# A change to a kernel

A Trainium2 kernel in Tile. Each change is traced through the code before it is run; then its result is given, and at the end why.

## The inputs

From the reference program:

~~~python
D_MODEL = 1024
BATCH = 1
SEQ = 1024
DEPTH = 1
GRID_W = 64
CTX_LEN = 256
N_MIXERS = 2
N_HY_LAYERS = (DEPTH + N_MIXERS - 1) // N_MIXERS
N_ML_LAYERS = DEPTH // N_MIXERS
EPS = 1e-6
SHORT_W = 3
HY_EMB_BANDS = 16
HY_EMB_DIM = 1 + 2 * HY_EMB_BANDS
HY_FILTER_WIDTH = 64
HY_MAX_DECAY = math.log(1e-2) / 0.3
HY_MIN_DECAY = math.log(1e-2) / 1.5
ML_INNER = 2 * D_MODEL
ML_HEADS = 4
ML_HEAD_DIM = ML_INNER // ML_HEADS
ML_QKV_BLOCK = 4
ML_N_BLOCKS = ML_INNER // ML_QKV_BLOCK
ML_CHUNK = 128
ML_NORM_EPS = 1e-5
FFN_HIDDEN = 2816
kernel_name = 'hyena_mlstm_prefix_dit'
~~~

The reference program's inputs, by name, type and shape:

~~~text
x: float32 [1, 1024, 1024]
c: float32 [1, 1024]
ctx: float32 [1, 256, 1024]
c_ctx: float32 [1024]
mod_w: float32 [1, 1024, 6144]
mod_b: float32 [1, 6144]
norm_g: float32 [1, 2, 1024]
final_g: float32 [1024]
hy_w_in: float32 [1, 1024, 3072]
hy_b_in: float32 [1, 3072]
hy_sc_w: float32 [1, 3, 3072]
hy_sc_b: float32 [1, 3072]
hy_f_w1: float32 [1, 33, 64]
hy_f_b1: float32 [1, 64]
hy_f_w2: float32 [1, 64, 64]
hy_f_b2: float32 [1, 64]
hy_f_w3: float32 [1, 64, 64]
hy_f_b3: float32 [1, 64]
hy_f_wout: float32 [1, 64, 2048]
hy_freq: float32 [1, 64]
hy_bias: float32 [1, 1024]
hy_w_out: float32 [1, 1024, 1024]
hy_b_out: float32 [1, 1024]
ml_w_in: float32 [0, 1024, 4096]
ml_conv_w: float32 [0, 3, 2048]
ml_conv_b: float32 [0, 2048]
ml_wq: float32 [0, 512, 4, 4]
ml_wk: float32 [0, 512, 4, 4]
ml_wv: float32 [0, 512, 4, 4]
ml_w_gate: float32 [0, 6144, 16]
ml_b_gate: float32 [0, 16]
ml_norm_w: float32 [0, 2048]
ml_skip: float32 [0, 2048]
ml_w_down: float32 [0, 2048, 1024]
ffn_w_up: float32 [1, 1024, 5632]
ffn_conv_w: float32 [1, 3, 3, 2816]
ffn_conv_b: float32 [1, 2816]
ffn_w_down: float32 [1, 2816, 1024]
~~~

## The kernel

This version passes the check below. Parts that the changes do not touch are left out, as marked.

~~~python
import math
from contextlib import ExitStack
import numpy as np
import concourse.bass as bass
import concourse.tile as tile
from concourse import mybir
from concourse._compat import with_exitstack
F32 = mybir.dt.float32
F32R = mybir.dt.float32r
AF = mybir.ActivationFunctionType
ALU = mybir.AluOpType
PSUM = bass.MemoryType.PSUM
DRAM = bass.MemoryType.DRAM
L = 1024
D = 1024
NF = 2048
FH = 2816
NHT = FH // 128
KT = D // 128
EPS = 1e-6
MAGIC = 12582912.0
C1 = 6.28125
C2 = float(np.float32(2 * math.pi - C1))
PI_LO = 3.1415925
class Kern:
    def __init__(self, ctx, tc, a):
        self.ctx, self.tc, self.nc, self.a = ctx, tc, tc.nc, a
    def pool(self, name, **kw):
        return self.ctx.enter_context(self.tc.tile_pool(name=name, **kw))
    def mm3(self, out, lh, ll, rh, rl, start, stop):
        mm = self.nc.tensor.matmul
        mm(out=out, lhsT=lh, rhs=rh, start=start, stop=False)
        mm(out=out, lhsT=lh, rhs=rl, start=False, stop=False)
        mm(out=out, lhsT=ll, rhs=rh, start=False, stop=stop)
    def split(self, hi, lo, src):
        self.nc.scalar.activation(out=hi, in_=src, func=AF.Copy)
        self.nc.vector.tensor_tensor(out=lo, in0=src, in1=hi.bitcast(F32), op=ALU.subtract)
    def bank(self, tag, name):
        return self.ps.tile([128, 512], F32, tag=tag, name=name, bufs=4)
    def run(self):
# ... lines 41 to 48 left out
        with ExitStack() as s1:
            self.fp = s1.enter_context(tc.tile_pool(name="fp", bufs=2))
            s2 = s1.enter_context(ExitStack())
            self.sp = s2.enter_context(tc.tile_pool(name="sp", bufs=1))
            self.filter_loads()
# ... lines 54 to 57 left out
            self.hT = {}
            for ct in (8, 16):
                self.prefetch(self.a["hy_w_in"][ct], f"in{ct}")
            self.filter_late()
            self.first_norm(0)
            self.first_norm(1)
            self.pads = [self.xtile(i, [128, L + 2], f"pad{i}") for i in range(2)]
            for p in self.pads:
                nc.vector.memset(p[:, 0:1], 0.0)
                nc.vector.memset(p[:, L + 1:L + 2], 0.0)
            self.main = self.main_gen()
            self.weave(self.plan1())
            s2.close()
            self.np_ = s1.enter_context(tc.tile_pool(name="np", bufs=1))
            self.weave(self.plan2())
            self.qsplit()
        self.fp = None
        self.op = self.pool("op", bufs=1)
        self.outproj()
        self.ffn_up()
        self.ffn_down()
    def xtile(self, i, shape, name):
        return self.xp.tile(shape, F32, tag=f"x{i}", name=name)
    def weave(self, plan):
        for gens, nmain in plan:
            steps = sum(n for n, _ in gens)
            g = self.chain(gens)
            done = 0
            for m in range(nmain):
                next(self.main)
                want = steps * (m + 1) // nmain
                while done < want:
                    next(g)
                    done += 1
            for _ in g:
                pass
    def chain(self, gens):
        for n, g in gens:
            for _ in range(n):
                if next(g, None) is None:
                    break
                yield 1
    def seq(self, *gs):
        for g in gs:
            yield from g
    def both(self, g, h):
        while True:
            a, b = next(g, None), next(h, None)
            if a is None and b is None:
                return
            yield 1
    def plan1(self):
        return [([(35, self.both(self.kern_gen(), self.slow(2, self.seq(self.mod_gen(2), self.mod_gen(4)))))], 8)]
    def slow(self, n, g):
        for _ in g:
            for _ in range(n):
                yield 1
    def plan2(self):
        return [
            ([(34, self.both(self.kspec_gen(), self.slow(4, self.mod_gen(3)))), (11, self.zfft_a(0))], 4),
            ([(20, self.zfft_b(0))], 4),
            ([(11, self.zfft_a(1)), (20, self.zfft_b(1))], 5),
            ([(11, self.gate_gen(0))], 2),
            ([(11, self.gate_gen(1))], 1),
        ]
    def consts(self):
        nc, a, cp = self.nc, self.a, self.cp
        self.ones = cp.tile([128, 128], F32, name="ones")
        nc.vector.memset(self.ones, 1.0)
        self.cvec = self.vec("c", [128, KT], nc.sync)
        self.scl = cp.tile([128, KT], F32, name="scl")
        nc.scalar.activation(out=self.scl, in_=self.cvec, func=AF.Silu)
        self.mshift = {ch: cp.tile([128, KT], F32, name=f"mod{ch}") for ch in (0, 1, 3, 4)}
        self.invn = cp.tile([128, KT], F32, name="invn")
        dr = self.dr
        self.dk = dr.tile([16, 128, D], F32, name="dk")
        self.kd = dr.tile([16, 128, D], F32, name="kd")
        self.dz = [dr.tile([16, 128, 512], F32, name=f"dz{h}") for h in range(2)]
        self.dd = [dr.tile([16, 128, 512], F32, name=f"dd{h}") for h in range(2)]
        self.du = dr.tile([NHT, 128, L], F32, name="du")
        self.dg = [dr.tile([128, D], F32, name=f"dg{i}") for i in range(2)]
    def vec(self, name, shape, eng):
        t = self.cp.tile(shape, F32, name="v_" + name)
        eng.dma_start(out=t, in_=self.a[name])
        return t
    def more_consts(self):
        nc, a, cp = self.nc, self.a, self.cp
        self.ident = self.vec("eye", [128, 128], nc.scalar)
        self.modb = self.vec("mod_b", [128, 6, KT], nc.scalar)
        self.ng = self.vec("norm_g", [128, 2, KT], nc.scalar)
        self.b_in = self.vec("hy_b_in", [128, 24], nc.gpsimd)
        self.sc_w = self.vec("hy_sc_w", [128, 24, 3], nc.gpsimd)
# ... lines 150 to 152 left out
        self.aih = cp.tile([128, 64], F32R, name="aih")
        self.ail = cp.tile([128, 64], F32R, name="ail")
        nc.gpsimd.dma_start(out=self.aih, in_=a["k_ai"][0])
        nc.gpsimd.dma_start(out=self.ail, in_=a["k_ai"][1])
    def htile(self, k, th, hl, name, dt=F32R):
        return self.hp.tile([128, 512], dt, tag=f"h{hl}{k}_{th}", name=name)
    def ftile(self, tag, name, dt=F32, bufs=3):
        return self.fp.tile([128, 512], dt, tag=tag, name=name, bufs=bufs)
    def filter_loads(self):
        nc, a, sp = self.nc, self.a, self.sp
        fw = self.fp.tile([128, 512], F32, tag="az", name="fw", bufs=1)
        nc.vector.memset(fw, 0.0)
        self.fw = [fw[0:66 if i == 0 else 128, 128 * i:128 * i + 128] for i in range(3)]
        self.pos = [self.ftile("kii", f"pos{h}", bufs=2) for h in range(2)]
        self.fv = sp.tile([128, 4], F32, name="fv")
# ... lines 168 to 175 left out
    def filter_late(self):
        nc, a, sp = self.nc, self.a, self.sp
        wo = self.wp.tile([128, D], F32, tag="raw", name="wo", bufs=3)
        nc.sync.dma_start(out=wo[0:64], in_=a["hy_f_wout"][:, 0:D])
        nc.sync.dma_start(out=wo[64:128], in_=a["hy_f_wout"][:, D:2 * D])
        self.woh = sp.tile([128, D], F32R, name="woh")
        self.wol = sp.tile([128, D], F32R, name="wol")
# ... lines 183 to 185 left out
        self.delta = sp.tile([128, D], F32, name="delta")
        nc.sync.dma_start(out=self.delta, in_=a["k_delta"].broadcast_to([128, D]))
        self.tneg = sp.tile([128, 16], F32, name="tneg")
        nc.sync.dma_start(out=self.tneg, in_=a["k_tneg"])
        self.akh = sp.tile([128, 128], F32R, name="akh")
        self.akl = sp.tile([128, 128], F32R, name="akl")
        nc.gpsimd.dma_start(out=self.akh, in_=a["k_a"][0])
        nc.gpsimd.dma_start(out=self.akl, in_=a["k_a"][1])
    def filter_mlp(self):
        nc, a, sp = self.nc, self.a, self.sp
        fv = self.fv
        self.s_h = sp.tile([128, 16, 128], F32R, name="s_h")
        self.s_l = sp.tile([128, 16, 128], F32R, name="s_l")
        zero = sp.tile([64, 1024], F32, tag="kacc", name="zero")
# ... lines 200 to 204 left out
        fb = self.cp.tile([128, 3], F32, name="fb")
        nc.vector.tensor_scalar(out=fb, in0=fv[:, 0:3], scalar1=fv[:, 3:4], scalar2=None, op0=ALU.mult)
        cur = [self.pos[hf][0:66] for hf in range(2)]
        for ly, w in enumerate(self.fw):
            for hf in range(2):
                p = self.bank("ax", f"mlp{hf}{ly}")
                nc.tensor.matmul(out=p, lhsT=w, rhs=cur[hf], start=True, stop=True)
                pre = self.ftile("r", f"pre{hf}{ly}")
                nc.scalar.activation(out=pre, in_=p, func=AF.Identity, scale=fv[:, 3:4], bias=fb[:, ly:ly + 1])
                n = self.ftile("o", f"n{hf}{ly}")
                nc.vector.tensor_scalar(out=n, in0=pre, scalar1=1.0 / (2 * math.pi), scalar2=MAGIC, op0=ALU.mult, op1=ALU.add)
                nc.vector.tensor_scalar(out=n, in0=n, scalar1=MAGIC, scalar2=None, op0=ALU.subtract)
                for c in (C1, C2):
                    nc.vector.scalar_tensor_tensor(out=pre, in0=n, scalar=-c, in1=pre, op0=ALU.mult, op1=ALU.add)
                nc.vector.tensor_scalar(out=pre, in0=pre, scalar1=PI_LO, scalar2=-PI_LO, op0=ALU.min, op1=ALU.max)
                h = self.ftile("t1", f"hs{hf}{ly}", bufs=2)
                nc.scalar.activation(out=h, in_=pre, func=AF.Sin)
                cur[hf] = h
        for hf in range(2):
            hv = cur[hf].rearrange("p (n i s) -> p n i s", n=8, i=16)
            for g in range(2):
# ... lines 226 to 228 left out
                dl = self.s_l[pr, :, o:o + 32].rearrange("p i (n s) -> p n i s", n=8)
                nc.scalar.activation(out=dh, in_=hv[pr], func=AF.Copy)
                nc.vector.tensor_tensor(out=dl, in0=hv[pr], in1=dh.bitcast(F32), op=ALU.subtract)
    def mod_gen(self, ch):
        nc, a = self.nc, self.a
        acc = [self.ftile("kii", f"macc{ch}{h}", bufs=2) for h in range(2)] if self.fp else [self.op.tile([128, 512], F32, tag="ot", name=f"macc{ch}{h}", bufs=2) for h in range(2)]
        for kt in range(KT):
            w = self.wp.tile([128, D], F32, tag="raw", name=f"mw{ch}_{kt}", bufs=3)
            nc.sync.dma_start(out=w, in_=a["mod_w"][kt * 128:kt * 128 + 128, ch * D:ch * D + D])
            for h in range(2):
                wv = w[:, h * 512:h * 512 + 512]
                if kt == 0:
                    nc.vector.tensor_scalar(out=acc[h], in0=wv, scalar1=self.scl[:, 0:1], scalar2=None, op0=ALU.mult)
                else:
                    nc.vector.scalar_tensor_tensor(out=acc[h], in0=wv, scalar=self.scl[:, kt:kt + 1], in1=acc[h], op0=ALU.mult, op1=ALU.add)
            if kt == KT - 1:
                if ch in (3, 4):
                    p = self.bank("ax", f"mv{ch}")
                    for j in range(KT):
                        nc.tensor.matmul(out=p[:, j:j + 1], lhsT=acc[j // 4][:, j % 4 * 128:j % 4 * 128 + 128], rhs=self.ones[:, 0:1], start=True, stop=True)
                    self.mod_fin(ch, p)
                else:
                    self.mod_row(ch, acc)
            yield 1
    def mod_fin(self, ch, p):
        nc = self.nc
        t = self.mshift[ch]
        nc.vector.tensor_tensor(out=t, in0=p[:, 0:KT], in1=self.modb[:, ch], op=ALU.add)
        if ch in (1, 4):
            nc.vector.scalar_tensor_tensor(out=t, in0=t, scalar=1.0, in1=self.ng[:, ch // 4], op0=ALU.add, op1=ALU.mult)
    def mod_row(self, ch, acc):
        nc = self.nc
        for h in range(2):
            b = self.ftile("r", f"mrow{ch}{h}") if self.fp else self.op.tile([128, 512], F32, tag="nt", name=f"mrow{ch}{h}", bufs=2)
            nc.sync.dma_start(out=b[0:1], in_=self.a["mod_b_row"][:, ch * D + h * 512:ch * D + h * 512 + 512])
            nc.vector.tensor_tensor(out=acc[h][0:1], in0=acc[h][0:1], in1=b[0:1], op=ALU.add)
            p = self.bank("ax", f"mr{ch}{h}")
            nc.tensor.matmul(out=p, lhsT=self.ones, rhs=acc[h], start=True, stop=True)
            if ch == 5:
                nc.scalar.activation(out=self.g2[:, h * 512:h * 512 + 512], in_=p, func=AF.Copy)
                continue
            o = self.ftile("o", f"mro{ch}{h}")
            nc.scalar.activation(out=o, in_=p, func=AF.Copy)
            nc.sync.dma_start(out=self.dg[0][:, h * 512:h * 512 + 512], in_=o)
    def mods_start(self):
        nc, a = self.nc, self.a
        ND = 2
        for ch in (1, 0):
            ps = [self.bank("mm", f"ms{ch}{h}") for h in range(2)]
            acc = [self.ftile("hl"[h], f"msa{ch}{h}") for h in range(2)]
            for kt in range(KT):
                for h in range(2):
                    wv = self.msw[ch, kt, h]
                    if kt == 0:
                        nc.vector.tensor_scalar(out=acc[h], in0=wv, scalar1=self.scl[:, 0:1], scalar2=None, op0=ALU.mult)
                    elif kt < ND:
                        nc.vector.scalar_tensor_tensor(out=acc[h], in0=wv, scalar=self.scl[:, kt:kt + 1], in1=acc[h], op0=ALU.mult, op1=ALU.add)
                    else:
                        nc.tensor.matmul(out=ps[h][0:1], lhsT=self.scl[:, kt:kt + 1], rhs=wv, start=kt == ND, stop=kt == KT - 1)
                    if kt == ND + 1:
                        nc.tensor.matmul(out=ps[h][0:1], lhsT=self.ones[:, 0:1], rhs=acc[h], start=False, stop=False)
            p = self.bank("ax", f"mv{ch}")
            for h in range(2):
                row = self.ftile("krr", f"mrow{ch}{h}", bufs=2)
                nc.vector.tensor_copy(out=row[0:1], in_=ps[h][0:1])
                for j in range(4):
                    nc.tensor.matmul(out=p[:, h * 4 + j:h * 4 + j + 1], lhsT=row[0:1, j * 128:j * 128 + 128], rhs=self.ones[0:1, 0:1], start=True, stop=True)
            self.mod_fin(ch, p)
    def rstd(self, ss, n, name):
        nc, cp = self.nc, self.cp
        v = cp.tile([128, n], F32, tag="rs_v", name=name + "v", bufs=2)
        nc.vector.tensor_scalar(out=v, in0=ss, scalar1=1.0 / D, scalar2=EPS, op0=ALU.mult, op1=ALU.add)
        r = cp.tile([128, n], F32, tag="rs_r", name=name + "r", bufs=2)
        nc.scalar.activation(out=r, in_=v, func=AF.Sqrt)
        nc.vector.reciprocal(out=r, in_=r)
        t = cp.tile([128, n], F32, tag="rs_t", name=name + "t", bufs=2)
        nc.vector.tensor_tensor(out=t, in0=r, in1=r, op=ALU.mult)
        nc.vector.tensor_tensor(out=t, in0=t, in1=v, op=ALU.mult)
        nc.vector.tensor_scalar(out=t, in0=t, scalar1=-0.5, scalar2=1.5, op0=ALU.mult, op1=ALU.add)
        nc.vector.tensor_tensor(out=r, in0=r, in1=t, op=ALU.mult)
        return r
    def norm_T(self, xs, g, sh, dst, junk, tmpf, name):
        nc, cp = self.nc, self.cp
        ss = cp.tile([128, 4], F32, tag="ss", name=name + "ss", bufs=2)
        for j, (x, _) in enumerate(xs):
            nc.scalar.activation(out=junk(), in_=x, func=AF.Square, accum_out=ss[:, j:j + 1])
        r = self.rstd(ss, 4, name)
        for j, (x, xn) in enumerate(xs):
            nc.vector.tensor_scalar(out=xn, in0=x, scalar1=r[:, j:j + 1], scalar2=None, op0=ALU.mult)
        for kt in range(KT):
            p = self.bank("ax", f"{name}p{kt}")
            for j, (_, xn) in enumerate(xs):
                nc.tensor.transpose(out=p[:, j * 128:j * 128 + 128], in_=xn[:, kt * 128:kt * 128 + 128], identity=self.ident)
            t = tmpf(f"{name}t{kt}")
            if kt % 2 == 0:
                nc.scalar.activation(out=t, in_=p, func=AF.Identity, scale=g[:, kt:kt + 1], bias=sh[:, kt:kt + 1])
            else:
                nc.vector.tensor_scalar(out=t, in0=p, scalar1=g[:, kt:kt + 1], scalar2=sh[:, kt:kt + 1], op0=ALU.mult, op1=ALU.add)
            h, l = dst(kt)
            self.split(h, l, t)
    def first_loads(self):
# ... lines 330 to 336 left out
        for ch in (1, 0):
            for kt in range(KT):
                for h in range(2):
                    w = self.htile(n // 4, n % 4 // 2, "hl"[n % 2], f"mw{ch}_{kt}{h}", F32)
# ... lines 341 to 344 left out
            if ch == 1:
                for t in range(4):
                    nc.sync.dma_start(out=self.xin[t], in_=a["x"][t * 128:t * 128 + 128])
    def first_norm(self, th):
        nc, a = self.nc, self.a
        xt = self.xin[th * 4:th * 4 + 4]
        def dst(kt):
            h = self.htile(kt, th, "h", f"hTh{kt}_{th}")
            l = self.htile(kt, th, "l", f"hTl{kt}_{th}")
            self.hT[kt, th] = (h, l)
            return h, l
        def junk():
            return self.sp.tile([128, D], F32, tag="kacc", name="junk")
        self.norm_T([(xt[j], xt[j]) for j in range(4)], self.mshift[1], self.mshift[0], dst, junk,
                    lambda n: self.ftile("r", n), f"n1{th}")
    def pipe(self, stages, items):
        items = list(items)
        state = {}
        for t in range(len(items) + len(stages) - 1):
            for j in range(len(stages) - 1, -1, -1):
                if 0 <= t - j < len(items):
                    it = items[t - j]
                    stages[j](it, state.setdefault(it, {}))
            yield 1
    def kern_gen(self):
        nc, a = self.nc, self.a
        acc = self.sp.tile([128, D], F32, tag="kacc", name="kacc")
        def s0(it, d):
            i, hf = it
            cs = slice(hf * 512, hf * 512 + 512)
            d["p"] = p = self.bank("ax", f"kp{i}{hf}")
            self.mm3(p, self.s_h[:, i], self.s_l[:, i], self.woh[:, cs], self.wol[:, cs], True, True)
            d["dec"] = dec = self.ftile("zs", f"dec{i}{hf}", bufs=2)
            nc.scalar.activation(out=dec, in_=self.delta[:, cs], func=AF.Exp, scale=self.tneg[:, i:i + 1])
        def s1(it, d):
            i, hf = it
            cs = slice(hf * 512, hf * 512 + 512)
            d["kn"] = kn = self.ftile("t1", f"kn{i}{hf}", bufs=2)
            nc.vector.tensor_tensor(out=kn, in0=d["p"], in1=d["dec"], op=ALU.mult)
            if i == 15:
                nc.scalar.activation(out=acc[:, cs], in_=kn, func=AF.Abs)
            else:
                ab = self.ftile("krr", f"ab{i}{hf}", bufs=2)
                nc.scalar.activation(out=ab, in_=kn, func=AF.Abs)
                nc.vector.tensor_tensor(out=acc[:, cs], in0=acc[:, cs], in1=ab, op=ALU.add)
            if i == 0:
                pn = self.bank("ax", f"pn{hf}")
                nc.tensor.matmul(out=pn[0:1, :], lhsT=self.ones[:, 0:1], rhs=acc[:, cs], start=True, stop=True)
                row = self.ftile("r", f"brow{hf}")
                nc.sync.dma_start(out=row[0:1], in_=a["hy_bias"][:, cs])
                nc.vector.tensor_tensor(out=row[0:1], in0=pn[0:1, :], in1=row[0:1], op=ALU.mult)
                nc.vector.tensor_tensor(out=kn[0:1, :], in0=kn[0:1, :], in1=row[0:1], op=ALU.add)
                pc = self.bank("ax", f"pc{hf}")
                for j in range(4):
                    nc.tensor.matmul(out=pc[:, j:j + 1], lhsT=acc[:, hf * 512 + j * 128:hf * 512 + j * 128 + 128], rhs=self.ones[:, 0:1], start=True, stop=True)
                nc.vector.reciprocal(out=self.invn[:, hf * 4:hf * 4 + 4], in_=pc[:, 0:4])
        def s2(it, d):
            i, hf = it
            h = self.ftile("h", f"kh{i}{hf}", F32R)
            l = self.ftile("l", f"kl{i}{hf}", F32R)
            self.split(h, l, d["kn"])
            d["p2"] = p2 = self.bank("ax", f"ka{i}{hf}")
            self.mm3(p2, self.akh, self.akl, h, l, True, True)
        def s3(it, d):
            i, hf = it
            o = self.ftile("o", f"ko{i}{hf}")
            nc.scalar.activation(out=o, in_=d["p2"], func=AF.Copy)
            nc.sync.dma_start(out=self.dk[:, i * 8:i * 8 + 8, hf * 512:hf * 512 + 512], in_=o)
        yield from self.pipe([s0, s1, s2, s3], [(i, hf) for i in range(15, -1, -1) for hf in range(2)])
    def bmat(self, name, k2):
        b = self.fp.tile([128, 256], F32R, tag="bm", name=f"{name}{k2}", bufs=4)
        self.nc.gpsimd.dma_start(out=b, in_=self.a[name][k2])
        return b[:, 0:128], b[:, 128:256]
    def kspec_gen(self):
        nc = self.nc
        bm = {}
        def s0(it, d):
            k2, hf = it
            if hf == 0:
                bm[k2] = self.bmat("k_b", k2)
            d["r"] = r = self.ftile("r", f"kr{k2}{hf}")
            nc.sync.dma_start(out=r, in_=self.dk[k2, :, hf * 512:hf * 512 + 512])
        def s1(it, d):
            k2, hf = it
            h = self.ftile("h", f"krh{k2}{hf}", F32R)
            l = self.ftile("l", f"krl{k2}{hf}", F32R)
            self.split(h, l, d["r"])
            d["p"] = p = self.bank("ax", f"ks{k2}{hf}")
            self.mm3(p, *bm[k2], h, l, True, True)
        def s2(it, d):
            k2, hf = it
            o = self.ftile("o", f"kso{k2}{hf}")
            nc.scalar.activation(out=o, in_=d["p"], func=AF.Copy)
            nc.sync.dma_start(out=self.kd[k2, :, hf * 512:hf * 512 + 512], in_=o)
        yield from self.pipe([s0, s1, s2], [(k2, hf) for k2 in range(16) for hf in range(2)])
    def wtile(self, src, name, shape3=None):
        nc = self.nc
        raw = self.wp.tile([128, D], F32, tag="raw", name="wr" + name, bufs=3)
        nc.sync.dma_start(out=raw if shape3 is None else raw.rearrange("p (a b) -> p a b", a=shape3), in_=src)
        h = self.wp.tile([128, D], F32R, tag="wh", name="wh" + name, bufs=2)
        l = self.wp.tile([128, D], F32R, tag="wl", name="wl" + name, bufs=2)
        return raw, h, l
    pre = {}
    def prefetch(self, src, name):
        if name not in self.pre:
            raw, wh, wl = self.wtile(src, name)
            self.split(wh, wl, raw)
            self.pre[name] = (wh, wl)
        return self.pre[name]
    def proj(self, src, name, tags=("mm", "mm")):
        wh, wl = self.prefetch(src, name)
        del self.pre[name]
        ps = [self.bank(tags[h], f"{name}p{h}") for h in range(2)]
        for h in range(2):
            for kt in range(KT):
                ks = slice(kt * 128, kt * 128 + 128)
                rh, rl = self.hT[kt, h]
                self.mm3(ps[h], wh[:, ks], wl[:, ks], rh, rl, kt == 0, kt == KT - 1)
        return ps
    def inproj(self, ct, out):
        nc = self.nc
        ps = self.proj(self.a["hy_w_in"][ct], f"in{ct}")
        pad = self.pads[self.npad % 2]
        self.npad += 1
        for h in range(2):
            nc.scalar.activation(out=pad[:, 1 + h * 512:513 + h * 512], in_=ps[h], func=AF.Identity, bias=self.b_in[:, ct:ct + 1])
        w = self.sc_w
        nc.scalar.activation(out=out, in_=pad[:, 1:L + 1], func=AF.Identity, scale=w[:, ct, 1:2], bias=self.sc_b[:, ct:ct + 1])
        nc.vector.scalar_tensor_tensor(out=out, in0=pad[:, 0:L], scalar=w[:, ct, 0:1], in1=out, op0=ALU.mult, op1=ALU.add)
        nc.vector.scalar_tensor_tensor(out=out, in0=pad[:, 2:L + 2], scalar=w[:, ct, 2:3], in1=out, op0=ALU.mult, op1=ALU.add)
    npad = 0
    def main_gen(self):
        nc = self.nc
        self.zq = {}
        self.x0 = {}
        for ct in range(8):
            x1 = self.xtile(2, [128, L], f"x1_{ct}")
            self.inproj(8 + ct, x1)
            yield 1
            v = self.xtile(3, [128, L], f"v_{ct}")
            self.inproj(16 + ct, v)
            if ct < 4:
                z = self.xtile(4 + ct, [128, 8, 16, 8], f"zq{ct}")
            else:
                z = self.np_.tile([128, 8, 16, 8], F32, tag=f"z{ct % 4}", name=f"zq{ct}")
            nc.vector.tensor_tensor(out=z.rearrange("p q n r -> p n q r"),
                                    in0=x1.rearrange("p (n q r) -> p n q r", n=16, q=8),
                                    in1=v.rearrange("p (n q r) -> p n q r", n=16, q=8), op=ALU.mult)
            self.zq[ct] = z
            yield 1
        for ct in range(8):
            if ct < 4:
                self.x0[ct] = self.np_.tile([128, L], F32, tag=f"g{ct}", name=f"x0_{ct}")
            else:
                self.x0[ct] = self.xtile(ct, [128, L], f"x0_{ct}")
            self.inproj(ct, self.x0[ct])
            yield 1
    def zfft_a(self, hf):
        nc, a = self.nc, self.a
        az = self.fp.tile([128, 512], F32R, tag="az", name=f"az{hf}", bufs=1)
        nc.gpsimd.dma_start(out=az, in_=a["k_az"])
        def s0(q, d):
            d["pt"] = pt = self.bank("ax", f"zt{hf}{q}")
            for j in range(4):
                nc.tensor.transpose(out=pt[:, j * 128:j * 128 + 128], in_=self.zq[hf * 4 + j][:, q].rearrange("p n r -> p (n r)"), identity=self.ident)
        def s1(q, d):
            d["h"] = self.ftile("h", f"zh{hf}{q}", F32R)
            d["l"] = self.ftile("l", f"zl{hf}{q}", F32R)
            self.split(d["h"], d["l"], d["pt"])
        def s2(q, d):
            for m in range(2):
                d[m] = p = self.bank("ax", f"za{hf}{q}{m}")
                self.mm3(p, az[:, m * 128:m * 128 + 128], az[:, 256 + m * 128:384 + m * 128], d["h"], d["l"], True, True)
        def s3(q, d):
            for m in range(2):
                o = self.ftile("o", f"zo{hf}{q}{m}")
                nc.scalar.activation(out=o, in_=d[m], func=AF.Copy)
                i = 2 * q + m
                nc.sync.dma_start(out=self.dz[hf][:, i * 8:i * 8 + 8], in_=o)
        yield from self.pipe([s0, s1, s2, s3], range(8))
    def zfft_b(self, hf):
        nc, a = self.nc, self.a
        cs = slice(hf * 512, hf * 512 + 512)
        def s0(k2, d):
            n = f"{hf}{k2}"
            d["b"] = self.bmat("k_b", k2)
            d["bi"] = self.bmat("k_bi", k2)
            d["r"] = r = self.ftile("r", "zr" + n)
            nc.sync.dma_start(out=r, in_=self.dz[hf][k2])
            d["krr"] = krr = self.ftile("krr", "krr" + n, bufs=2)
            d["kii"] = kii = self.ftile("kii", "kii" + n, bufs=2)
            for g in range(2):
                nc.sync.dma_start(out=krr[64 * g:64 * g + 64], in_=self.kd[k2, 0:64, cs])
                nc.sync.dma_start(out=kii[64 * g:64 * g + 64], in_=self.kd[k2, 64:128, cs])
            if k2 == 0:
                nc.sync.dma_start(out=krr[64:65], in_=self.kd[0, 64:65, cs])
                nc.vector.memset(kii[0:1], 0.0)
                nc.vector.memset(kii[64:65], 0.0)
        def s1(k2, d):
            n = f"{hf}{k2}"
            h = self.ftile("h", "zbh" + n, F32R)
            l = self.ftile("l", "zbl" + n, F32R)
            self.split(h, l, d["r"])
            d["p"] = p = self.bank("ax", "zs" + n)
            self.mm3(p, *d["b"], h, l, True, True)
        def s2(k2, d):
            n = f"{hf}{k2}"
            p = d["p"]
            zs = self.ftile("zs", "zsw" + n, bufs=2)
            nc.scalar.activation(out=zs[0:64], in_=p[64:128], func=AF.Copy, scale=-1.0)
            nc.scalar.activation(out=zs[64:128], in_=p[0:64], func=AF.Copy)
            d["t1"] = t1 = self.ftile("t1", "t1" + n, bufs=2)
            nc.vector.tensor_tensor(out=t1, in0=p, in1=d["krr"], op=ALU.mult)
            nc.vector.tensor_tensor(out=zs, in0=zs, in1=d["kii"], op=ALU.mult)
            nc.vector.tensor_tensor(out=t1, in0=t1, in1=zs, op=ALU.add)
        def s3(k2, d):
            n = f"{hf}{k2}"
            yh = self.ftile("h", "yh" + n, F32R)
            yl = self.ftile("l", "yl" + n, F32R)
            self.split(yh, yl, d["t1"])
            d["p2"] = p2 = self.bank("ax", "zd" + n)
            self.mm3(p2, *d["bi"], yh, yl, True, True)
        def s4(k2, d):
            o = self.ftile("o", f"zdo{hf}{k2}")
            nc.scalar.activation(out=o, in_=d["p2"], func=AF.Copy)
            nc.sync.dma_start(out=self.dd[hf].rearrange("i (k s) c -> i k s c", k=16)[:, k2], in_=o)
        yield from self.pipe([s0, s1, s2, s3, s4], range(16))
    def gate_gen(self, hf):
        nc = self.nc
        def s0(ip, d):
            for j in range(2):
                i = 2 * ip + j
                d["r", j] = r = self.ftile("r", f"gr{hf}{i}")
                nc.sync.dma_start(out=r, in_=self.dd[hf][i])
        def s1(ip, d):
            for j in range(2):
                i = 2 * ip + j
                h = self.ftile("h", f"gh{hf}{i}", F32R)
                l = self.ftile("l", f"gl{hf}{i}", F32R)
                self.split(h, l, d["r", j])
                d["p", j] = p = self.bank("ax", f"gp{hf}{i}")
                self.mm3(p[0:64], self.aih, self.ail, h, l, True, True)
        def s2(ip, d):
            d["y"] = y = self.ftile("t1", f"gy{hf}{ip}", bufs=2)
            for j in range(2):
                nc.scalar.activation(out=y[64 * j:64 * j + 64], in_=d["p", j][0:64], func=AF.Copy)
            d["pt"] = pt = self.bank("ax", f"gt{hf}{ip}")
            for c in range(4):
                nc.tensor.transpose(out=pt[:, c * 128:c * 128 + 128], in_=y[:, c * 128:c * 128 + 128], identity=self.ident)
        def s3(ip, d):
            pt = d["pt"]
            for c in range(4):
                xv = self.x0[hf * 4 + c].rearrange("p (n i r) -> p n i r", n=16, i=8)[:, :, ip]
                nc.vector.tensor_tensor(out=xv, in0=pt[:, c * 128:c * 128 + 128].rearrange("p (r n) -> p n r", n=16), in1=xv, op=ALU.mult)
        yield from self.pipe([s0, s1, s2, s3], range(8))
    def qsplit(self):
        self.q = q = {}
        for ct in range(KT):
            for th in range(2):
                h = self.htile(ct, th, "h", f"qh{ct}_{th}")
                l = self.htile(ct, th, "l", f"ql{ct}_{th}")
                self.split(h, l, self.x0[ct][:, th * 512:th * 512 + 512])
                q[ct, th] = (h, l)
    def outproj(self):
        nc, a, op, q = self.nc, self.a, self.op, self.q
        g1 = op.tile([128, D], F32, tag="bc0", name="g1")
        nc.sync.dma_start(out=g1, in_=self.dg[0])
        g1b = op.tile([128, D], F32, tag="bc1", name="g1b")
        nc.sync.dma_start(out=g1b, in_=a["hy_b_out"].broadcast_to([128, D]))
        nc.vector.tensor_tensor(out=g1b, in0=g1b, in1=g1, op=ALU.mult)
        self.x1 = [self.xtile(t, [128, D], f"x1o_{t}") for t in range(8)]
        h2T = {}
        for th in range(2):
            x1 = self.x1[th * 4:th * 4 + 4]
            for j in range(4):
                t = th * 4 + j
                nc.sync.dma_start(out=x1[j], in_=a["x"][t * 128:t * 128 + 128])
                nc.vector.tensor_tensor(out=x1[j], in0=x1[j], in1=g1b, op=ALU.add)
            for dh in range(2):
                ds = slice(dh * 512, dh * 512 + 512)
                ps = [self.bank("mm" if dh == 0 else "ax", f"op{th}{dh}{j}") for j in range(4)]
                for cp in range(4):
                    src = a["hy_w_out"].rearrange("(j a p) d -> j p a d", a=2, p=128)[cp][:, :, ds]
                    raw, wh, wl = self.wtile(src, f"o{th}{dh}{cp}", 2)
                    for b in range(2):
                        ct = 2 * cp + b
                        bs = slice(b * 512, b * 512 + 512)
                        sc = self.invn[:, ct:ct + 1]
                        nc.scalar.activation(out=wh[:, bs], in_=raw[:, bs], func=AF.Copy, scale=sc)
                        nc.vector.scalar_tensor_tensor(out=wl[:, bs], in0=raw[:, bs], scalar=sc, in1=wh[:, bs].bitcast(F32), op0=ALU.mult, op1=ALU.subtract)
                        qh, ql = q[ct, th]
                        for j in range(4):
                            js = slice(j * 128, j * 128 + 128)
                            self.mm3(ps[j], qh[:, js], ql[:, js], wh[:, bs], wl[:, bs], ct == 0, ct == KT - 1)
                for j in range(4):
                    t = op.tile([128, 512], F32, tag="ot", name=f"ot{th}{dh}{j}", bufs=2)
                    nc.vector.tensor_tensor(out=t, in0=ps[j], in1=g1[:, ds], op=ALU.mult)
                    nc.vector.tensor_tensor(out=x1[j][:, ds], in0=x1[j][:, ds], in1=t, op=ALU.add)
            def dst(kt):
                if th == 0:
                    h = op.tile([128, 512], F32R, tag=f"h2h{kt}", name=f"h2h{kt}_0")
                    l = op.tile([128, 512], F32R, tag=f"h2l{kt}", name=f"h2l{kt}_0")
                else:
                    h = self.htile(kt, 0, "h", f"h2h{kt}_1")
                    l = self.htile(kt, 0, "l", f"h2l{kt}_1")
                h2T[kt, th] = (h, l)
                return h, l
            xn = [op.tile([128, D], F32, tag=f"xn{j}", name=f"xn{th}{j}") for j in range(4)]
            self.norm_T([(x1[j], xn[j]) for j in range(4)], self.mshift[4], self.mshift[3], dst,
                        lambda: op.tile([128, D], F32, tag="junk", name="junk2"),
                        lambda n: op.tile([128, 512], F32, tag="nt", name=n, bufs=2), f"n2{th}")
        self.hT = h2T
    def ffn_up(self):
        nc, a, op = self.nc, self.a, self.op
        pads = [op.tile([128, 18, 66], F32, name=f"fpad{i}", tag=f"fpad{i}") for i in range(2)]
        for p in pads:
            nc.vector.memset(p, 0.0)
        self.g2 = op.tile([128, D], F32, tag="bc0", name="g2")
        mods = self.mod_gen(5)
        for t in range(NHT):
            next(mods, None)
            g = self.proj(a["ffn_w_up"][NHT + t], f"ug{t}")
            pad = pads[t % 2]
            acc = op.tile([128, L], F32, tag=f"xn{t % 2}", name=f"facc{t}")
            for h in range(2):
                nc.scalar.activation(out=pad[:, 1 + 8 * h:9 + 8 * h, 1:65], in_=g[h].rearrange("p (r c) -> p r c", r=8), func=AF.Copy)
            for h in range(2):
                nc.scalar.activation(out=acc[:, h * 512:h * 512 + 512], in_=g[h], func=AF.Identity, scale=self.cw[:, t, 4:5], bias=self.cb[:, t:t + 1])
            av = acc.rearrange("p (r c) -> p r c", r=16)
            for dy in range(3):
                for dx in range(3):
                    if dy == 1 and dx == 1:
                        continue
                    i = dy * 3 + dx
                    nc.vector.scalar_tensor_tensor(out=av, in0=pad[:, dy:dy + 16, dx:dx + 64], scalar=self.cw[:, t, i:i + 1], in1=av, op0=ALU.mult, op1=ALU.add)
            s = op.tile([128, L], F32, tag=f"xn{2 + t % 2}", name=f"fs{t}")
            nc.scalar.activation(out=s, in_=acc, func=AF.Silu)
            aa = self.proj(a["ffn_w_up"][t], f"ua{t}", ("ax", "ax"))
            for h in range(2):
                hs = slice(h * 512, h * 512 + 512)
                nc.vector.tensor_tensor(out=s[:, hs], in0=aa[h], in1=s[:, hs], op=ALU.mult)
            nc.sync.dma_start(out=self.du[t], in_=s)
    def ffn_down(self):
        nc, a, op = self.nc, self.a, self.op
        g2 = self.g2
        fg = op.tile([128, D], F32, tag="bc1", name="fg")
        nc.sync.dma_start(out=fg, in_=a["final_g"].broadcast_to([128, D]))
        for th in range(2):
            ps = [[self.bank("mm" if dh == 0 else "ax", f"dn{th}{j}{dh}") for dh in range(2)] for j in range(4)]
            LAST = 2
            held = []
            for kt in range(NHT):
                raw, wh, wl = self.wtile(a["ffn_w_down"][kt * 128:kt * 128 + 128], f"d{th}{kt}")
                self.split(wh, wl, raw)
                ur = op.tile([128, 512], F32, tag="nt", name=f"ur{th}{kt}", bufs=2)
# ... lines 700 to 706 left out
                for j in range(4):
                    js = slice(j * 128, j * 128 + 128)
                    for dh in range(2):
                        ds = slice(dh * 512, dh * 512 + 512)
                        self.mm3(ps[j][dh], uh[:, js], ul[:, js], wh[:, ds], wl[:, ds], kt == 0, False)
            for j in range(4):
                js = slice(j * 128, j * 128 + 128)
                for kt, uh, ul, wh, wl in held:
                    for dh in range(2):
                        ds = slice(dh * 512, dh * 512 + 512)
                        self.mm3(ps[j][dh], uh[:, js], ul[:, js], wh[:, ds], wl[:, ds], False, kt == NHT - 1)
                self.finish(th, j, ps[j], g2, fg)
    def finish(self, th, j, ps, g2, fg):
        nc, op, cp = self.nc, self.op, self.cp
        n = f"{th}{j}"
        y = op.tile([128, D], F32, tag=f"xn{j % 2}", name="y" + n)
# ... lines 723 to 726 left out
        ss = cp.tile([128, 1], F32, tag="ss1", name="ssf" + n, bufs=2)
        jk = op.tile([128, D], F32, tag="junk", name="jk" + n)
        nc.scalar.activation(out=jk, in_=y, func=AF.Square, accum_out=ss)
        r = self.rstd(ss, 1, "rf" + n)
        o = op.tile([128, D], F32, tag=f"xn{2 + j % 2}", name="of" + n)
# ... lines 732 to 735 left out
def hyena_ffn_kernel(ctx: ExitStack, tc: tile.TileContext, a):
    Kern(ctx, tc, a).run()
def _r12(x):
    m, e = np.frexp(x)
    return np.ldexp(np.rint(m * 4096.0) / 4096.0, e)
def _hilo(x):
    hi = _r12(x)
    lo = _r12(x - hi)
    return hi.astype(np.float32), lo.astype(np.float32)
def _constants():
    p = np.arange(128)
    n2, n1s = p // 4, p % 4
    A = np.zeros((128, 128))
    for k2 in range(16):
# ... lines 750 to 764 left out
    B = np.zeros((16, 128, 128))
    Bi = np.zeros((16, 128, 128))
    for k2 in range(1, 16):
        th = 2 * np.pi * ((n1[:, None] * (k2 + 32 * k1)[None, :]) % NF) / NF
# ... lines 769 to 779 left out
    th = 2 * np.pi * ((n1[:, None] * k[None, :]) % NF) / NF
# ... lines 781 to 834 left out
    def cols(v, n):
        return v.reshape(n, 128).T
# ... lines 837 to 862 left out
def kernel(**inputs):
# ... lines 864 to 872 left out
    for n, v in arrays.items():
        key = f"in_{n}_dram"
        feed[key] = np.ascontiguousarray(v)
        a[n] = nc.dram_tensor(key, v.shape, mybir.dt.from_np(v.dtype), kind="ExternalInput").ap()
    a["out"] = nc.dram_tensor("out_0_dram", (L, D), F32, kind="ExternalOutput").ap()
# ... lines 878 to 882 left out
~~~

## The check

Each version is built for the chip and then run in the instruction-level simulator with its race detector on. The run must end, and the outputs must be finite and agree with the reference within bounds. A version can fail by a data race, a semaphore race, a deadlock, NaN or inf, wrong values, a read of memory that it has not written, or a refusal by the build. The simulator fills memory that was never written with NaN and refuses most reads of bytes that still belong to an earlier tile. Tile gives a tile its slot at its first write; tiles of one tag take their slots in the order in which the code first writes them, while other ready work may be reordered; a deadlock over slots is found when the kernel is built.

## Change 1, to the kernel above

~~~diff
--- before.py
+++ after.py
@@ -79,46 +79,40 @@
     def xtile(self, i, shape, name):
         return self.xp.tile(shape, F32, tag=f"x{i}", name=name)
     def weave(self, plan):
-        for gens, nmain in plan:
-            steps = sum(n for n, _ in gens)
-            g = self.chain(gens)
-            done = 0
+        for nmain, gens in plan:
+            done = [0] * len(gens)
             for m in range(nmain):
                 next(self.main)
-                want = steps * (m + 1) // nmain
-                while done < want:
-                    next(g)
-                    done += 1
-            for _ in g:
-                pass
-    def chain(self, gens):
-        for n, g in gens:
-            for _ in range(n):
-                if next(g, None) is None:
-                    break
-                yield 1
-    def seq(self, *gs):
-        for g in gs:
-            yield from g
-    def both(self, g, h):
-        while True:
-            a, b = next(g, None), next(h, None)
-            if a is None and b is None:
-                return
-            yield 1
+                while True:
+                    lag = [(done[j] + 1) * nmain / n for j, (n, g) in enumerate(gens)]
+                    j = min(range(len(gens)), key=lambda j: lag[j])
+                    if lag[j] > m + 1 + 1e-9:
+                        break
+                    next(gens[j][1], None)
+                    done[j] += 1
+            for _, g in gens:
+                if g not in self.keep:
+                    for _ in g:
+                        pass
+    keep = ()
     def plan1(self):
-        return [([(35, self.both(self.kern_gen(), self.slow(2, self.seq(self.mod_gen(2), self.mod_gen(4)))))], 8)]
-    def slow(self, n, g):
-        for _ in g:
-            for _ in range(n):
-                yield 1
+        kern0, kern1 = self.kern_gen(0), self.kern_gen(1)
+        return [
+            (4, [(19, kern0), (8, self.mod_gen(2))]),
+            (4, [(19, kern1), (18, self.kspec_gen(0)), (8, self.mod_gen(4))]),
+        ]
     def plan2(self):
+        ks = self.kspec_gen(1)
+        g0 = self.gate_gen(0)
+        z1 = self.zfft_b(1)
+        self.keep = (ks, z1, g0)
         return [
-            ([(34, self.both(self.kspec_gen(), self.slow(4, self.mod_gen(3)))), (11, self.zfft_a(0))], 4),
-            ([(20, self.zfft_b(0))], 4),
-            ([(11, self.zfft_a(1)), (20, self.zfft_b(1))], 5),
-            ([(11, self.gate_gen(0))], 2),
-            ([(11, self.gate_gen(1))], 1),
+            (2, [(11, self.zfft_a(0)), (4, ks)]),
+            (6, [(20, self.zfft_b(0)), (14, ks)]),
+            (2, [(11, self.zfft_a(1)), (8, self.mod_gen(3))]),
+            (2, [(10, z1)]),
+            (2, [(10, z1), (7, g0)]),
+            (2, [(4, g0), (11, self.gate_gen(1))]),
         ]
     def consts(self):
         nc, a, cp = self.nc, self.a, self.cp
@@ -366,9 +360,11 @@
                     it = items[t - j]
                     stages[j](it, state.setdefault(it, {}))
             yield 1
-    def kern_gen(self):
+    def kern_gen(self, hf):
         nc, a = self.nc, self.a
-        acc = self.sp.tile([128, D], F32, tag="kacc", name="kacc")
+        if hf == 0:
+            self.kacc = self.sp.tile([128, D], F32, tag="kacc", name="kacc")
+        acc = self.kacc
         def s0(it, d):
             i, hf = it
             cs = slice(hf * 512, hf * 512 + 512)
@@ -410,18 +406,16 @@
             o = self.ftile("o", f"ko{i}{hf}")
             nc.scalar.activation(out=o, in_=d["p2"], func=AF.Copy)
             nc.sync.dma_start(out=self.dk[:, i * 8:i * 8 + 8, hf * 512:hf * 512 + 512], in_=o)
-        yield from self.pipe([s0, s1, s2, s3], [(i, hf) for i in range(15, -1, -1) for hf in range(2)])
+        yield from self.pipe([s0, s1, s2, s3], [(i, hf) for i in range(15, -1, -1)])
     def bmat(self, name, k2):
         b = self.fp.tile([128, 256], F32R, tag="bm", name=f"{name}{k2}", bufs=4)
         self.nc.gpsimd.dma_start(out=b, in_=self.a[name][k2])
         return b[:, 0:128], b[:, 128:256]
-    def kspec_gen(self):
+    def kspec_gen(self, hf):
         nc = self.nc
-        bm = {}
         def s0(it, d):
             k2, hf = it
-            if hf == 0:
-                bm[k2] = self.bmat("k_b", k2)
+            d["bm"] = self.bmat("k_b", k2)
             d["r"] = r = self.ftile("r", f"kr{k2}{hf}")
             nc.sync.dma_start(out=r, in_=self.dk[k2, :, hf * 512:hf * 512 + 512])
         def s1(it, d):
@@ -430,13 +424,13 @@
             l = self.ftile("l", f"krl{k2}{hf}", F32R)
             self.split(h, l, d["r"])
             d["p"] = p = self.bank("ax", f"ks{k2}{hf}")
-            self.mm3(p, *bm[k2], h, l, True, True)
+            self.mm3(p, *d["bm"], h, l, True, True)
         def s2(it, d):
             k2, hf = it
             o = self.ftile("o", f"kso{k2}{hf}")
             nc.scalar.activation(out=o, in_=d["p"], func=AF.Copy)
             nc.sync.dma_start(out=self.kd[k2, :, hf * 512:hf * 512 + 512], in_=o)
-        yield from self.pipe([s0, s1, s2], [(k2, hf) for k2 in range(16) for hf in range(2)])
+        yield from self.pipe([s0, s1, s2], [(k2, hf) for k2 in range(16)])
     def wtile(self, src, name, shape3=None):
         nc = self.nc
         raw = self.wp.tile([128, D], F32, tag="raw", name="wr" + name, bufs=3)
@@ -591,16 +585,26 @@
             d["pt"] = pt = self.bank("ax", f"gt{hf}{ip}")
             for c in range(4):
                 nc.tensor.transpose(out=pt[:, c * 128:c * 128 + 128], in_=y[:, c * 128:c * 128 + 128], identity=self.ident)
+        if hf == 1:
+            self.y1 = [self.np_.tile([128, L], F32, tag=f"z{c}", name=f"y1_{c}") for c in range(4)]
         def s3(ip, d):
             pt = d["pt"]
+            if hf == 1:
+                for c in range(4):
+                    yv = self.y1[c].rearrange("p (n i r) -> p n i r", n=16, i=8)[:, :, ip]
+                    nc.scalar.activation(out=yv, in_=pt[:, c * 128:c * 128 + 128].rearrange("p (r n) -> p n r", n=16), func=AF.Copy)
+                return
             for c in range(4):
                 xv = self.x0[hf * 4 + c].rearrange("p (n i r) -> p n i r", n=16, i=8)[:, :, ip]
                 nc.vector.tensor_tensor(out=xv, in0=pt[:, c * 128:c * 128 + 128].rearrange("p (r n) -> p n r", n=16), in1=xv, op=ALU.mult)
         yield from self.pipe([s0, s1, s2, s3], range(8))
     def qsplit(self):
+        nc = self.nc
         self.q = q = {}
-        for ct in range(KT):
-            for th in range(2):
+        for ct in range(4, 8):
+            nc.vector.tensor_tensor(out=self.x0[ct], in0=self.x0[ct], in1=self.y1[ct - 4], op=ALU.mult)
+        for th in range(2):
+            for ct in range(KT):
                 h = self.htile(ct, th, "h", f"qh{ct}_{th}")
                 l = self.htile(ct, th, "l", f"ql{ct}_{th}")
                 self.split(h, l, self.x0[ct][:, th * 512:th * 512 + 512])
~~~

### Trace

**1. The hunks in order.**
- `weave`: entries become `(nmain, gens)`, with a lag-driven interleave and a `keep` tuple. `chain`, `seq`, `both` and `slow` go.
- `plan1`/`plan2`: filter halves are split; `kspec`, `zfft_b(1)` and `gate_gen(0)` span phases. Tags under new overlap: "ax" (4 banks), "bm" (4), "r", "h", "l", "o" (3), "t1" (2).
- `kern_gen(hf)`: `kacc` is allocated by the first half only, and items cover one half.
- `kspec_gen(hf)`: one `bmat` load per item, kept in `d["bm"]`.
- `gate_gen`: for hf 1 the result goes to `y1` (np tags z0..z3).
- `qsplit`: multiplies `x0[4..7]` by `y1`; the split order becomes th-major.

**2. Step counts in `weave`.** A generator advances while `(done + 1) * nmain / n <= m + 1`. At the last m this reaches exactly done = n, and n + 1 exceeds the bound. Pipe lengths are items + stages − 1: kern 19, kspec 18, zfft_a 11, zfft_b 20, gate 11, mod 8. The plans give ks 4 + 14 = 18, z1 10 + 10 = 20, g0 7 + 4 = 11. All complete; nothing follows a last yield that would be lost. Main advances 8 + (2+6+2+2+2+2) = 24, which matches 16 + 8 yields of `main_gen`.

**3. Does each producer come before its consumer in code?**
- `kspec_gen(0)` reads `dk` columns 0:512 in plan1's second phase; kern0 finished in the first.
- kern1 finishes in plan1, before ks.
- `zfft_b(0)` reads `kd` columns 0:512, finished in plan1. z1 reads columns 512:1024 in phase 4; ks ended in phase 2.
- `zfft_a(1)` needs zq4..7. They come from main yields 10, 12, 14, 16, and phase 3 begins after yield 16.
- g0 multiplies x0[0..3], from yields 17..20; phase 5 starts after 20.
- gate 1 reads `dd[1]` after z1's 20th step.

Every order holds, and Tile tracks the DRAM tiles.

**4. `kacc`.** Generator bodies run at the first `next`, so kern0 sets `self.kacc` in phase 1 and kern1 reads it in phase 2. At i = 15 each half is written by `AF.Abs` before `acc + ab`. The matmuls read only `acc[:, cs]` or that half's 128-column pieces. The other half being unwritten during kern0 is harmless.

**5. `y1`.** Its tags z0..z3 held zq4..7, last read by `zfft_a(1)` in phase 3, so the slots come free before `s3` of gate 1. Sizes agree: 8·16·8 = 1024 floats. The eight `ip` writes cover i = 0..7, hence all of it, before `qsplit`. ScalarE may read fp32 PSUM and write SBUF. Deferring the multiplication lets gate 1 run before x0[6] and x0[7] exist (yields 23, 24), and `qsplit` follows all of them. x0[4..7] in tags x4..x7 replace zq0..3, finished in plan2's first phase.

**6. "ax" in the early phases.** Live banks after a step: kern 2, kspec 1, zfft_a 3 (two za, one pt), zfft_b 2. kern1 + kspec is 3, and `mv` is transient. zfft_a(0) + ks is exactly 4. The next zfft_a step frees two, takes two, frees pt, takes pt, never above 4. zfft_a(1) + mod 3 is 3 + 1. "kii": mod 3 holds both slots in phase 3, but zfft_b(0) was drained and z1 has not begun. No trouble here.

**7. "bm" in phase 2: does it deadlock?** zfft_b keeps bi(t), bi(t−1), bi(t−2) and b(t), that is 4; ks holds one more, so 5 against `bufs=4`. When bi(t) finds no slot, the holders are bi(t−2), bi(t−1), b(t) and ks bm(u). The order by lag is zb .3, ks .43, zb .6, ks .86, zb .9, zb 1.2. If a ks step follows, its `s1` multiplies with bm(u), which has its slot, and needs only h, l and an ax bank (3 in use); bm(u) frees and bi(t) enters. Then bm(u+1) waits until the next zb step's `s3(t−2)` releases bi(t−2), which needs t1(t−2) and nothing from bm(u+1). If two zb steps follow one another, `s3` again frees the oldest bi. The release never depends on the blocked tile, so this is a stall rather than a cycle.

**8. "ax" in phase 5.** z1 holds p2z and pz; gate holds pt, p0 and p1: 5 against 4. Say p1 is blocked. The following z step's `s4` copies p2z out, so p1 enters. Its `s3` bank then waits on `s2` reading pz, which needs zs and t1 slots but no bank. The new pz then waits for the gate's `s3` reading pt, or, if another z step is next, for `s4` reading p2z. Both readers are ready. "r" is 2 + 1 = 3, which fits. "t1" is one for z plus a transient y: 2.

**9. Phase 6, both gates.** Wanted: 6 banks and 4 "r" tiles against 4 and 3. On entry g0 holds r(6)×2, p(5)×2, pt(4). g1's step 0 loads r0a; r0b waits. Step 1 splits r0a, freeing it for r0b; p_a takes the fourth bank and p_b waits, its h held (1 of 3). g0's t = 7: `s3(4)` reads pt(4) and p_b enters; `s2(5)` frees two banks and takes pt(5); p(6)a enters, p(6)b waits. g1's t = 2: `s2(0)` reads p_a and p_b, which lets p(6)b and pt1(0) in; p1a and p1b wait with two h's held. g1's t = 3: reading pt1(0) lets p1a in; copying p1a out lets p1b in; then pt1(1). Each wait for a bank ends through a ScalarE or VectorE reader of an older bank, while the blocked instruction is a matmul, so even engine order makes no loop there. The last trips only drain.

**10. The rest.** `qsplit`'s reordering touches h tags that are separate per (k, th). PSUM collisions, about which the Trainium skill's PSUM page warns for two engines in one bank and quadrant, are ordered by Tile within a tile, and live tiles never share a bank. Callers of the removed helpers are gone from the printed lines. Lines 41–48 and 54–57 are unseen, so nothing is inferred from them.

**11. Weighing.** The data order is sound and the arithmetic is the same product. The riskiest places are the oversubscribed "bm", "ax" and "r" tags. Each closes by the oldest-first reading of `for j in range(len(stages) - 1, -1, -1)`, which makes releases independent of blocked tiles. A pass is forecast, with leftover doubt about a slot deadlock found at build.

Verdict before the run: it passes the check (chance of passing: 80 in 100).

### Result

The version passed the check.

## Why change 1 passed

A near version produced NaN or inf:

~~~text
NonfiniteError: dd1_88 has 28672 nan elements, 43.75%
~~~

From that version to this one:

~~~diff
--- before.py
+++ after.py
@@ -111,6 +111,7 @@
             (6, [(20, self.zfft_b(0)), (14, ks)]),
             (2, [(11, self.zfft_a(1)), (8, self.mod_gen(3))]),
-            (3, [(12, z1)]),
-            (3, [(8, z1), (11, g0), (6, self.gate_gen(1))]),
+            (2, [(10, z1)]),
+            (2, [(10, z1), (7, g0)]),
+            (2, [(4, g0), (11, self.gate_gen(1))]),
         ]
     def consts(self):
~~~

The easiest place to break is the read `in_=self.dd[hf][i]` in `gate_gen`. It takes all 128 rows of one `i`, while each `zfft_b` step fills only 8 of them through `[:, k2]`. All 16 `k2` must therefore be stored before the first gate step.

The deciding rule comes from the code and from Tile's tracking: a read waits only for writes already issued. A write later in the code cannot supply it.

In this version `(4, g0), (11, self.gate_gen(1))` stands alone in the last phase, after both `(10, z1)` entries. `s4` for `k2` = 15 runs at z1's 20th step, so `dd[1]` is complete.

The near version ran 12 z1 steps, which stored `k2` 0 to 7. It then put `(8, z1)`, `(11, g0)` and `(6, self.gate_gen(1))` in one phase. By lag the order there is g0 at 0.27, z1 at 0.375 and gate 1 at 0.5, so one more z1 step stored `k2` = 8. Nine of 16 groups were written and 7 were missing: 7 · 8 · 512 = 28672 of 65536 elements, or 43.75%. That is exactly the message on `dd1_88`.

On a chip. No chip run of this version is shown, and a pass in the simulator leaves that open.

The trace in hindsight. The forecast was right. Step 3 decided it: "gate 1 reads `dd[1]` after z1's 20th step", supported by the step 2 count 10 + 10 = 20. Step 11 put the risk in the "bm", "ax" and "r" tags, while the near run broke on the order step 3 had closed.

Step 5 is false in "before x0[6] and x0[7] exist (yields 23, 24)": phase 5 ends at yield 22, and `next(self.main)` makes yield 23 before gate 1's first step, so only `x0[7]` comes later.

The pass settles the slot doubts of steps 7 to 9 for the build. No step rested on left-out lines.

To carry over. When a schedule interleaves a producer that stores strips of a DRAM tile with a consumer that reads across all the strips, count the producer's steps issued before the consumer's first read, pipeline lag included.
